# A change to a kernel

A Trainium2 kernel in Tile. Each change is traced through the code before it is run; then its result is given, and at the end why.

## The inputs

From the reference program:

~~~python
D_MODEL = 1024
BATCH = 1
SEQ = 256
DEPTH = 1
GRID_W = 64
CTX_LEN = 256
EPS = 1e-6
S5_WIDTH = D_MODEL
S5_GROUP = 16
S5_GROUPS = S5_WIDTH // S5_GROUP
S5_STATE = 64
S5_DT_MIN = 1e-3
S5_DT_MAX = 1e-1
SSD_WIDTH = 2 * D_MODEL
SSD_HEADDIM = 64
SSD_HEADS = SSD_WIDTH // SSD_HEADDIM
SSD_GROUPS = 8
SSD_HPG = SSD_HEADS // SSD_GROUPS
SSD_STATE = 128
SSD_CONV = 5
SSD_CHUNK = 128
SSD_CONV_DIM = SSD_WIDTH + 2 * SSD_GROUPS * SSD_STATE
SSD_DT_MIN = 1e-3
SSD_DT_MAX = 1e-1
IN_STATE_COLS = S5_WIDTH + SSD_CONV_DIM + 2 * SSD_HEADS
IN_COLS = IN_STATE_COLS + SSD_WIDTH + 2 * D_MODEL
IN_SPLITS = (S5_WIDTH, S5_WIDTH + SSD_CONV_DIM, IN_STATE_COLS, IN_STATE_COLS + SSD_WIDTH, IN_STATE_COLS + SSD_WIDTH + D_MODEL)
N_EXPERTS = 32
TOP_K = 4
D_EXPERT = D_MODEL
SWIGLU_ALPHA = 1.702
SWIGLU_LIMIT = 7.0
MOE_BLOCK = 128
kernel_name = 'hybrid_s5_ssd_moe_dit_block'
~~~

The reference program's inputs, by name, type and shape:

~~~text
x: float32 [1, 256, 1024]
c: float32 [1, 1024]
ctx: float32 [1, 256, 1024]
c_ctx: float32 [1024]
ada_w: float32 [1, 1024, 6144]
ada_b: float32 [1, 6144]
norm_mix_w: float32 [1, 1024]
w_in: float32 [1, 1024, 9280]
s5_lam_re: float32 [1, 2, 64, 64]
s5_lam_im: float32 [1, 2, 64, 64]
s5_log_dt: float32 [1, 2, 64]
s5_b_re: float32 [1, 2, 64, 64, 16]
s5_b_im: float32 [1, 2, 64, 64, 16]
s5_c_re: float32 [1, 2, 64, 16, 64]
s5_c_im: float32 [1, 2, 64, 16, 64]
s5_d: float32 [1, 1024]
s5_glu_w: float32 [1, 1024, 1024]
s5_glu_b: float32 [1, 1024]
ssd_conv_w: float32 [1, 5, 4096]
ssd_conv_b: float32 [1, 4096]
ssd_dt_bias: float32 [1, 2, 32]
ssd_a_log: float32 [1, 2, 32]
ssd_d: float32 [1, 32]
ssd_norm_w: float32 [1, 2048]
w_branch_a: float32 [1, 1024, 1024]
w_branch_b: float32 [1, 2048, 1024]
w_out: float32 [1, 1024, 1024]
norm_ffn_w: float32 [1, 1024]
router_w: float32 [1, 1024, 32]
router_b: float32 [1, 32]
moe_w_gate: float32 [1, 32, 1024, 1024]
moe_b_gate: float32 [1, 32, 1024]
moe_w_up: float32 [1, 32, 1024, 1024]
moe_b_up: float32 [1, 32, 1024]
moe_w_down: float32 [1, 32, 1024, 1024]
moe_b_down: float32 [1, 32, 1024]
final_norm_w: float32 [1024]
~~~

## The kernel

This version passes the check below. Parts that the changes do not touch are left out, as marked.

~~~python
import math
from contextlib import ExitStack
import concourse.bass as bass
import concourse.tile as tile
from concourse import mybir
from concourse.masks import make_identity
F32 = mybir.dt.float32
F32R = mybir.dt.float32r
BF16 = mybir.dt.bfloat16
I32 = mybir.dt.int32
U32 = mybir.dt.uint32
AF = mybir.ActivationFunctionType
ALU = mybir.AluOpType
ET = mybir.EngineType
PSUM = bass.MemoryType.PSUM
DRAM = bass.MemoryType.DRAM
P = 128
D = 1024
KD = D // P
NTOK = 256
EPS = 1e-6
NE = 32
NG = 8
CAP = 64
LATER = 11
DOWN = 0, 1, 4, 5, 2, 3, 6, 7
NBW = 12, 5
START, SHARE = 0, .15
NW, NH = 4, 6
LOOK = 2
LATE = 6
WARM = 4
S5POS = 0, 1, 3, 5
PRIO = dict(gemm=-0.5, conv=-1, prep=-0.5, out=-0.2, decay=0, vgen=-0.2, states=-0.5, wgen=0, tables=0.5, other=-0.5)
PACE = dict(prep=1, out=1, decay=3, vgen=1, states=1, wgen=2, tables=1)
NEAR = 260
BUFS = dict(xtok=1, bt=1, cv=2, back=2, xl=2)
ISSUE = 60
def bcast(ap, axis, n):
    a = ap.unsqueeze(axis)
    shape = list(a.shape)
    shape[axis] = n
    return a.to_broadcast(shape)
def build(tc, I, out):
# ... lines 45 to 48 left out
    const = es.enter_context(tc.tile_pool(name="const", bufs=1))
    dram = es.enter_context(tc.tile_pool(name="dram", bufs=1, space=DRAM))
    ident = const.tile([P, P], F32, name="ident")
    make_identity(nc, ident)
    ones = const.tile([P, P], F32, name="ones")
    pool.memset(ones, 1.0)
    def tri(name, base, cm, step, t=None):
        t = const.tile([P, P], F32, name=name) if t is None else t
        pool.affine_select(out=t, in_=ones, compare_op=ALU.is_ge, fill=0.0, base=base,
                           pattern=[[step, P]], channel_multiplier=cm)
        return t
    triUL = const.tile([P, 2, P], F32, name="triUL")
# ... lines 61 to 64 left out
    epsc = const.tile([P, 1], F32, name="epsc")
    dve.memset(epsc, EPS)
    halfpi = const.tile([P, 1], F32, name="halfpi")
    dve.memset(halfpi, math.pi / 2)
    md = dram.tile([2, 4, 512], F32, name="md")
    def modrow(dst, v):
        act.dma_start(dst, md.rearrange("h j n -> (h j) n")[2 * v:2 * v + 2].rearrange("a n -> (a n)").partition_broadcast(P))
    keep = es.enter_context(tc.tile_pool(name="keep", bufs=1))
    late = ExitStack()
    L = late.enter_context(tc.tile_pool(name="late", bufs=1))
    W = late.enter_context(tc.tile_pool(name="wstream", bufs=NW))
    H = late.enter_context(tc.tile_pool(name="whi", bufs=NH))
    ps = late.enter_context(tc.tile_pool(name="ps", bufs=1, space=PSUM))
    front = ExitStack()
    F = front.enter_context(tc.tile_pool(name="front", bufs=1, side="right"))
    def mm_ps(name="mm"):
        return ps.tile([P, 512], F32, tag="mm", name=name, bufs=2)
    def aux_ps(name="aux"):
        return ps.tile([P, 512], F32, tag="aux", name=name, bufs=2)
    def s5_ps(name="s5"):
        return ps.tile([P, 512], F32, tag="s5", name=name, bufs=2)
    def y_ps(name="yps"):
        return ps.tile([P, 512], F32, tag=name, name=name, bufs=1)
    cc = F.tile([P, 2, KD], F32, name="cc")
    sp.dma_start(cc, I["ccol"])
    xall = [F.tile([P, D], F32, tag=("R", "et", "rt", "et")[t], name="xall", bufs=1 + t % 2) for t in range(4)]
    for t in range(4):
        act.dma_start(xall[t], (I["xp"], I["ctx"])[t // 2][t % 2 * P:t % 2 * P + P, :])
    s5p = F.tile([P, 3, 64], F32, tag="cv3", name="s5p", bufs=BUFS["cv"])
    sp.dma_start(s5p, I["s5p"])
    def param(shape, src, name):
        t = F.tile(shape, F32, name=name)
        pool.dma_start(t, src)
        return t
    adab1 = param([P, 16], I["adab1"], "adab1")
    nmw = param([P, KD], I["nmw"], "nmw")
    wdt = F.tile([P, KD, 64], F32, tag="cv0", name="wdt", bufs=BUFS["cv"])
    pool.dma_start(wdt, I["wdt"])
    arow = F.tile([P, 64], F32, tag="cv1", name="arow", bufs=BUFS["cv"])
    pool.dma_start(arow, I["alog"].partition_broadcast(P))
    dtb = F.tile([P, 64], F32, tag="cv2", name="dtb", bufs=BUFS["cv"])
# ... lines 106 to 111 left out
    glub = L.tile([P, 8], F32, name="glub")
    pool.dma_start(glub, I["glub"])
    s5b = L.tile([P, 2, 64, 16], F32, tag="l8a", name="s5b")
    pool.dma_start(s5b, I["s5b"])
    sil = F.tile([P, 2, KD], F32, name="sil")
    act.activation(sil, cc, AF.Silu)
    scl = F.tile([P, KD, 32], F32, name="scl")
    dve.tensor_copy(scl[:, :, 0:16], bcast(sil[:, 0, :], 2, 16))
    dve.tensor_copy(scl[:, :, 16:32], bcast(sil[:, 1, :], 2, 16))
    ss = F.tile([P, 4], F32, name="ss")
    for t in range(4):
        junk = F.tile([P, D], F32, tag="xw1", name="junk")
        act.activation(junk, xall[t], AF.Square, accum_out=ss[:, t:t + 1])
    rstd = F.tile([P, 4], F32, name="rstd")
    act.activation(rstd, ss, AF.Sqrt, scale=1.0 / D, bias=epsc)
# ... lines 127 to 129 left out
    xT = L.tile([P, KD, 512], F32, tag="ybT", name="xT")
# ... lines 131 to 135 left out
    uh = [keep.tile([P, 4, 512], F32R, tag=f"uh{i}", name=f"uh{i}") for i in range(2)]
    ul = [(keep, L)[i].tile([P, 4, 512], F32R, tag=f"ul{i}", name=f"ul{i}") for i in range(2)]
    s5 = {}
    def s5_discretise():
        lr, li, ld = s5p[:, 0, :], s5p[:, 1, :], s5p[:, 2, :]
        n = [0]
        both = F.tile([P, 32, 64], F32, tag="Y", name="s5small")
        E, small = both[:, 0:18].rearrange("p (a k) g -> p a k g", a=2), both[:, 18:32]
        def t():
            n[0] += 1
            return small[:, n[0] - 1, :]
# ... lines 147 to 155 left out
        act.activation(th, x, AF.Tanh, scale=0.5)
        r8 = F.tile([P, 64], F32, name="r8")
        act.activation(r8, x, AF.Exp, scale=8.0)
        MAGIC = 12582912.0
# ... lines 160 to 170 left out
        act.activation(sn, y, AF.Sin, scale=0.5)
        act.activation(ab, y, AF.Abs, scale=0.5)
        act.activation(cs, ab, AF.Sin, scale=-1.0, bias=halfpi)
        em = ex
        mask = F.tile([P, 64], I32, tag="rot", name="s5mask", bufs=2)
# ... lines 176 to 202 left out
        fri = F.tile([P, 2, 64], F32, tag="adab", name="s5f")
# ... lines 204 to 214 left out
        tw = F.tile([P, 4, 64], F32, tag="dg", name="s5tw")
        def cmul(o0, o1, a0, a1, b, nb):
            w = tw[:, :nb, :]
            ar, ai = E[:, 0, a0:a1, :], E[:, 1, a0:a1, :]
            br, bi = bcast(E[:, 0, b, :], 1, nb), bcast(E[:, 1, b, :], 1, nb)
            dve.tensor_mul(w, ai, bi)
            dve.tensor_mul(E[:, 0, o0:o1, :], ar, br)
            dve.tensor_sub(E[:, 0, o0:o1, :], E[:, 0, o0:o1, :], w)
            dve.tensor_mul(w, ai, br)
            dve.tensor_mul(E[:, 1, o0:o1, :], ar, bi)
            dve.tensor_add(E[:, 1, o0:o1, :], E[:, 1, o0:o1, :], w)
# ... lines 226 to 228 left out
        EP = L.tile([P, 2, 9, 64], F32, name="EP")
        pool.tensor_copy(EP[0:64], E[0:64])
        pool.tensor_copy(EP[64:128], E[64:128, :, ::-1, :])
        root = F.tile([P, 2, 64], F32, name="root")
        c_, s_ = cosy, sy
# ... lines 234 to 239 left out
        s5.update(EP=EP, r8=r8, root=root, f=(fr, fi), w=tw.rearrange("p a b -> p (a b)").rearrange("p (g h) -> p g h", h=16))
# ... lines 241 to 254 left out
    s5["Bb"] = F.tile([P, 2, 66, 16], F32, name="Bb")
    pool.memset(s5["Bb"][:, :, 64:66, :], 0.0)
    def warm(n, bank):
        for _ in range(n):
            tc.keep_in_program_order(pe.matmul(bank[:, 0:256], ident, triUL.rearrange("p a b -> p (a b)"), start=True, stop=True))
    def matvec(pe, dst, wt, c, k):
        for j in range(4):
            pe.matmul(dst[32 * j:32 * j + 32, c * P:(c + 1) * P], scl[:, k], wt[:, j * P:(j + 1) * P], start=(k == 0), stop=(k == KD - 1))
    def ada_tile(n):
        n %= NW + NH
        return W.tile([P, 512], F32, tag="w", name="ada") if n < NW else H.tile([P, 512], F32, tag="h", name="ada")
    modc = F.tile([P, 2, 2, KD], F32, name="modc")
    sc1 = F.tile([P, 2, KD], F32, name="sc1")
    m1, m1t = aux_ps(), aux_ps()
    for c in range(4):
# ... lines 270 to 273 left out
        r1 = F.tile([P, P], F32, tag="us", name="r1")
        act.copy(r1, m1[:, c * P:(c + 1) * P])
        pe.transpose(m1t[:, c * P:(c + 1) * P], r1, ident)
        k2 = slice(2 * c, 2 * c + 2)
        dve.tensor_tensor(modc[:, :, :, k2], m1t[:, c * P:(c + 1) * P].rearrange("p (s k w r) -> p w s k r", s=2, k=2, w=2)[:, :, :, :, 0],
                          bcast(adab1.rearrange("p (s k) -> p s k", s=2)[:, :, k2], 1, 2), op=ALU.add)
        dve.scalar_tensor_tensor(sc1[:, :, k2], modc[:, :, 1, k2], 1.0, bcast(nmw[:, k2], 1, 2), op0=ALU.add, op1=ALU.mult)
        for k in (2 * c, 2 * c + 1):
            h_, l_ = uh[k // 4][:, k % 4], ul[k // 4][:, k % 4]
            for wh in range(2):
                o = slice(wh * 256, wh * 256 + 256)
                a, b = sc1[:, wh, k:k + 1], modc[:, wh, 0, k:k + 1]
                act.activation(h_[:, o], xT[:, k, o], AF.Identity, scale=a, bias=b)
                dve.tensor_scalar(xT[:, k, o], xT[:, k, o], a, b, op0=ALU.mult, op1=ALU.add)
            dve.tensor_tensor(l_, xT[:, k], h_.bitcast(F32), op=ALU.subtract)
    def mm3(out, a, b, first, last):
        pe.matmul(out, a[0], b[0], start=first, stop=False)
        pe.matmul(out, a[0], b[1], start=False, stop=False)
        pe.matmul(out, a[1], b[0], start=False, stop=last)
    def split(src, lo):
        w = W.tile([P, 512], F32, tag="w", name="w")
        sp.dma_start(w, src)
        hi = H.tile([P, 512], F32R, tag="h", name="hi")
        act.copy(hi, w)
        low = H.tile([P, 512], F32R, tag="h", name="low")
        lo.tensor_tensor(low, w, hi.bitcast(F32), op=ALU.subtract)
        return hi, low
    U_dram = [dram.tile([P, 8, 64], F32, name=f"U{ct}") for ct in range(8)]
    def column(src, x, n, lo):
        pt = mm_ps()
        nk = src.shape[1]
        for k in range(nk):
            kk = k % 4
            if kk == 0:
                w = split(src[:, k:k + 4].rearrange("p k c -> p (k c)"), lo)
            mm3(pt[:, 0:n], [a[:, kk * P:(kk + 1) * P] for a in w], x(k), k == 0, k == nk - 1)
        return pt
    def ux(n):
        return lambda k: (uh[k // 4][:, k % 4, 0:n], ul[k // 4][:, k % 4, 0:n])
    id16 = F.tile([P, 16], F32, name="id16")
    for j in range(4):
        dve.tensor_copy(id16[32 * j:32 * j + 32, :], ident[32 * j:32 * j + 32, 32 * j:32 * j + 16])
    dsm = {}
    def ssd_dt():
        act.activation(arow, arow, AF.Exp)
        wdh = H.tile([P, KD, 64], F32R, tag="h", name="wdh")
        act.copy(wdh, wdt)
        wdl = H.tile([P, KD, 64], F32R, tag="h", name="wdl")
        dve.tensor_tensor(wdl, wdt, wdh.bitcast(F32), op=ALU.subtract)
        pd = aux_ps()
        for k in range(KD):
            mm3(pd[0:64], (wdh[:, k], wdl[:, k]), ux(512)(k), k == 0, k == KD - 1)
        dtr = F.tile([64, 512], F32, tag="Ut", name="dtr")
# ... lines 327 to 331 left out
        dtt = F.tile([P, 4, 4, 64], F32, tag="et", name="dtt", bufs=2)
        dtt = [dtt[:, i] for i in range(4)] + [F.tile([P, 4, 64], F32, tag="xtok", name="dtq", bufs=BUFS["xtok"])]
        def tt():
            n[0] += 1
            return dtt[n[0]]
        x, e, s_, s2, q = tt(), tt(), tt(), tt(), tt()
        dve.tensor_tensor(x, pt[:, 0:256].rearrange("p (t c) -> p t c", t=4), bcast(dtb, 1, 4), op=ALU.add)
        act.activation(e, x, AF.Abs)
        act.activation(e, e, AF.Exp, scale=-1.0)
        dve.tensor_scalar(s_, e, 2.0, None, op0=ALU.add)
        dve.reciprocal(s_, s_)
        dve.tensor_mul(s_, s_, e)
        dve.tensor_mul(s2, s_, s_)
        dve.tensor_scalar(q, s2, 1.0 / 15, None, op0=ALU.mult)
        for c_ in (13, 11, 9, 7, 5, 3):
            dve.scalar_tensor_tensor(q, q, 1.0 / c_, s2, op0=ALU.add, op1=ALU.mult)
        dve.scalar_tensor_tensor(q, q, 1.0, s_, op0=ALU.add, op1=ALU.mult)
        dve.tensor_scalar(x, x, 0.0, None, op0=ALU.max)
        dt = F.tile([P, 4, 64], F32, tag="dg", name="dt")
        dve.scalar_tensor_tensor(dt, q, 2.0, x, op0=ALU.mult, op1=ALU.add)
        dtA = F.tile([P, 4, 64], F32, tag="Cn", name="dtA")
        dve.scalar_tensor_tensor(dtA, dt, -1.0, bcast(arow, 1, 4), op0=ALU.mult, op1=ALU.mult)
        pr = aux_ps()
        pc = aux_ps()
        for c_ in range(2):
            for d_, tr in ((0, triU), (1, triL)):
                cols = slice(32 * d_, 32 * d_ + 32)
                pe.matmul(pr[cols, c_ * P:(c_ + 1) * P], dtA[:, c_, cols], tr, start=True, stop=True)
                pe.matmul(pc[:, c_ * 64 + 32 * d_:c_ * 64 + 32 * d_ + 32], tr, dtA[:, c_, cols], start=True, stop=True)
        arows = F.tile([64, 256], F32, tag="us", name="arows")
        act.copy(arows, pr[0:64, 0:256])
        acd = dram.tile([64, 256], F32, name="acd")
        act.dma_start(acd, arows)
        lnd = F.tile([P, 2, 64], F32, name="lnd")
        act.activation(lnd, dt[:, 0:2], AF.Ln)
        acs = F.tile([P, 2, 64], F32, name="acs")
        dve.tensor_tensor(acs, pc[:, 0:128].rearrange("p (c h) -> p c h", c=2), lnd, op=ALU.subtract)
        pw = aux_ps()
        f_, b_ = slice(0, 32), slice(32, 64)
        terms = [
            [(triLs, 2, f_), (ones, 3, f_)], [(triLs, 3, f_)],
# ... lines 373 to 376 left out
        for i, tl in enumerate(terms):
            for j, (m_, t_, cl) in enumerate(tl):
                pe.matmul(pw[:, 32 * i:32 * i + 32], m_, dtA[:, t_, cl], start=(j == 0), stop=(j == len(tl) - 1))
        wend = F.tile([P, 8, 32], F32, name="wend")
        act.activation(wend.rearrange("p a b -> p (a b)"), pw[:, 0:256], AF.Exp)
        for i, tk, cl in ((0, 2, f_), (1, 3, f_), (2, 2, b_), (3, 3, b_), (4, 0, f_), (5, 1, b_)):
            dve.tensor_mul(wend[:, i, :], wend[:, i, :], dt[:, tk, cl])
        dsm.update(lnd=lnd, acs=acs, wend=wend, acd=acd)
    ybT = L.tile([P, 16, 256], F32, tag="ybT", name="ybT")
    gate = {}
    pin = tc.keep_in_program_order
    def mixers():
        plan = Plan(nc)
        pe, dve, act, pool, sp = plan.pe, plan.dve, plan.act, plan.pool, plan.sp
        tile_, mark, slot = plan.tile, plan.mark, plan.slot
        EP, Bb, r8, root = s5["EP"], s5["Bb"], s5["r8"], s5["root"]
        lnd, wend, acs, acd = dsm["lnd"], dsm["wend"], dsm["acs"], dsm["acd"]
        cols = []
        def add(kind, src, n, *who):
            cols.append((kind, src, n, who))
        n = 0
        for g in range(NG):
# ... lines 399 to 408 left out
        def gemm():
            blocks = [(i, k) for i, c in enumerate(cols) for k in range(0, KD, 4)]
            seq, raw, cut = blocks, {}, {}
            def load(b):
                raw[b] = tile_(W, [P, 512], F32, "w", NW)
                i, k = b
                sp.dma_start(raw[b], cols[i][1][:, k:k + 4].rearrange("p k c -> p (k c)"))
            def parts_of(b):
# ... lines 417 to 422 left out
                low = tile_(H, [P, 512], F32R, "h", NH)
                lo.tensor_tensor(low, w, hi.bitcast(F32), op=ALU.subtract)
                cut[b] = hi, low
                n = seq.index(b) + NW
# ... lines 427 to 434 left out
            for n, b in enumerate(seq):
                if n + LOOK < len(seq):
                    yield from parts_of(seq[n + LOOK])
                i, k = b
                kind, src, w_, who = cols[i]
                if k == 0:
                    if i >= 2:
# ... lines 442 to 455 left out
        def take(*who):
            i = where[who]
            return i, acc[i], ("col", i)
        def modulations():
            sums = tile_(L, [P, 4, 512], F32, "l8a")
            ring = [sums[:, 0:2], tile_(F, [P, 2, 512], F32, "Toe")]
            for n in range(33):
# ... lines 463 to 480 left out
                for j in range(4):
                    o = slice(32 * j, 32 * j + 32)
                    sp.dma_start(bt[o], I["adab2"][h, j].partition_broadcast(32))
                yield "dve", bt, m2
# ... lines 485 to 488 left out
        def sigmoids():
            for v in (1, 0):
                n = 4 - 2 * v
                tags = ("xl", "xl", "mb", "mb") if v else ("bt", "l4a")
                for m in range(8):
                    yield "act", ("col", where["gate", v, m]), ("out", NG - 1), ("ymm", 3 * (1 - v)), AF.Sigmoid
                    if m % n == 0:
                        t_ = tile_(L, [P, n, 256], F32, tags[m // n], 1 + v)
                    i, pt, _ = take("gate", v, m)
                    gate[v, m] = t_[:, m % n]
                    act.activation(gate[v, m], pt[:, 0:256], AF.Sigmoid)
                    mark(("free", i))
# ... lines 501 to 534 left out
        Bd = [dram.tile([16, 4, 2, P], F32, name=f"Bd{n}") for n in range(16)]
        Ed = dram.tile([8, 64, 2, P], F32, name="Ed")
# ... lines 537 to 556 left out
        def vgen():
            for n in range(16):
# ... lines 559 to 561 left out
                B = tile_(F, [P, 4, 2, P], F32, "V")
                E = tile_(F, [P, 4, 2, P], F32, "vT")
# ... lines 564 to 582 left out
        def tables():
            for qt in range(4):
# ... lines 585 to 587 left out
                T = tile_(F, [P, 2, 16, 34], F32, "T")
                R = tile_(F, [P, 16, 64], F32, "R")
# ... lines 590 to 612 left out
        def states():
            for qt in range(4):
                yield "dve", ("T", qt)
                T, R = tabs.pop(qt)
                Y = tile_(F, [P, 2, 16, 64], F32, "Y")
# ... lines 618 to 654 left out
                S = tile_(L, [P, 2, 16, 32], F32, "l4a")
# ... lines 656 to 668 left out
        def outputs():
            for qt in range(4):
# ... lines 671 to 680 left out
                sd = dram.tile([32, 4, 4, 240], F32, name=f"strip{qt}")
                Wts = {}
                def gen(b):
# ... lines 684 to 690 left out
                    for j in range(4):
                        g = qt * 16 + 4 * j + b
                        o = slice(32 * j, 32 * j + 32)
                        for ri in range(2):
                            pe.matmul(pb[o, 0:P], Bb[64:128, ri, g:g + 2, :].rearrange("p g h -> p (g h)"),
# ... lines 696 to 700 left out
                    for part in range(2):
                        for j in range(4):
                            g = qt * 16 + 4 * j + b
                            o = slice(32 * j, 32 * j + 32)
                            for ri in range(2):
                                if part == 0:
# ... lines 707 to 716 left out
                def apply(b):
                    yield "pe", ("S", qt)
                    for ri in range(2):
                        for j in range(4):
                            pe.matmul(yb[32 * j:32 * j + 32, b * P:(b + 1) * P], Ss[qt][:, ri, 4 * j + b],
                                      Wts[b][:, ri, j].rearrange("p t h -> p (t h)"),
                                      start=(b == 0 and ri == 0), stop=False, skip_group_check=True)
# ... lines 724 to 738 left out
                for half in range(2):
# ... lines 740 to 746 left out
                    for b in range(2):
                        for j in range(4):
                            c_ = (2 * half + b) * P
                            pe.matmul(yb[32 * j:32 * j + 32, c_:c_ + P], Ul[:, j // 2, j % 2 * 4 + 2 * half + b, :], Toe[:, b, j, :],
                                      start=False, stop=(half == 1 and b == 1), skip_group_check=True)
                yield "act", yb
# ... lines 753 to 756 left out
                for t in range(8):
                    for r_ in range(2):
                        o = slice(64 * r_, 64 * r_ + 64)
                        pe.matmul(pt[o, t * 64:(t + 1) * 64], yc[:, t].rearrange("p b h -> p (b h)"),
                                  ident.rearrange("p (k r c) -> p r k c", k=2, r=2)[:, r_], start=True, stop=True)
# ... lines 762 to 765 left out
        def conv(first):
            for n in range(first, 4 * NG, 2):
# ... lines 768 to 773 left out
                o = tile_(F, [P, ns, 256], F32, f"cv{i}", BUFS["cv"])
                act.activation(o, pt, AF.Identity, scale=cw[:, ch, 2:3], bias=cbias[:, ch:ch + 1])
                for kk in (0, 1, 3, 4):
                    yield "dve", o
                    d_ = kk - 2
                    lo, hi = max(0, -d_), 256 - max(0, d_)
                    dve.scalar_tensor_tensor(o[:, :, lo:hi], pt[:, :, lo + d_:hi + d_], cw[:, ch, kk:kk + 1], o[:, :, lo:hi],
                                             op0=ALU.mult, op1=ALU.add)
                mark(("free", c))
# ... lines 783 to 786 left out
        def gates_z():
            for g in range(NG):
                for i in range(2):
                    yield ("act", ("col", where["ssd", g, 4 + i]), AF.Silu) + ((("out", g - BUFS["cv"]),) if g >= BUFS["cv"] else ())
                    if i == 0:
                        zt = cv[g, 4] = tile_(F, [P, 2, 256], F32, "zt", BUFS["cv"])
                    c, pt, _ = take("ssd", g, 4 + i)
                    act.activation(zt[:, i, :], pt[:, 0:256], AF.Silu)
                    mark(("free", c))
                mark(("z", g))
        dec = {}
        def decays():
            for n in range(2 * NG):
                g, d_ = n // 2, n % 2
                plan.at("decay", n / (2 * NG))
                yield ("sp", slot("rt", 1)) + ((("used", n - 1),) if n else ())
                rt = tile_(F, [P, 4, 256], F32, "rt")
                sp.dma_start(rt, acd[32 * d_ + 4 * g:32 * d_ + 4 * g + 4, :].partition_broadcast(P))
                et = tile_(F, [P, 4, 256], F32, "et", 2)
                for h in range(4):
                    yield "dve", rt
                    for c_ in range(2):
                        hh = 32 * d_ + 4 * g + h
                        dve.tensor_scalar(et[:, h, c_ * P:(c_ + 1) * P], rt[:, h, c_ * P:(c_ + 1) * P],
                                          acs[:, c_, hh:hh + 1], lnd[:, c_, hh:hh + 1], op0=ALU.subtract, op1=ALU.min)
                yield "act", et, AF.Exp
                act.activation(et, et, AF.Exp)
                act.activation(rt, rt, AF.Exp)
                yield "pool", rt, ("cv", g, 3)
                pool.tensor_tensor(rt, rt, bcast(cv[g, 3][:, 0], 1, 4), op=ALU.mult)
                dec[n] = rt, et
                mark(("dec", n))
        def aux():
            return tile_(ps, [P, 512], F32, "aux", 2, True)
        ready = {}
        def prep():
            for g in range(NG):
                plan.at("prep", g / NG)
                h4 = slice(4 * g, 4 * g + 4)
                def scale(dst, src, i):
                    dve.tensor_tensor(dst.rearrange("p a (h c) -> p a h c", h=4), src.rearrange("p a (h c) -> p a h c", h=4),
                                      bcast(wend[:, i:i + 2, h4], 3, 64), op=ALU.mult)
                def tokens(s_):
                    px = aux()
                    for c_ in range(2):
                        for i in range(2):
                            pe.transpose(px[:, c_ * 256 + i * P:c_ * 256 + (i + 1) * P], cv[g, i][:, s_, c_ * P:(c_ + 1) * P], ident)
                    return px.rearrange("p (c x) -> p c x", c=2)
                yield ("pe", slot("aux", 2), ("cv", g, 0), ("cv", g, 1)) + ((("out", g - BUFS["back"]),) if g >= BUFS["back"] else ())
                px = tokens(1)
                yield "dve", px
                xw = tile_(F, [P, 4, 256], F32, "xw1")
                scale(xw[:, 0:2], px, 0)
                yield "dve", px
                scale(xw[:, 2:4], px, 2)
                yield "pe", slot("aux", 2), ("cv", g, 2)
                BT = cv[g, 2]
# ... lines 844 to 850 left out
                CT = cv[g, 3]
                pcb = aux()
                for c_ in range(2):
                    pe.matmul(pcb[:, c_ * P:(c_ + 1) * P], BT[:, 0, c_ * P:(c_ + 1) * P], CT[:, 0, c_ * P:(c_ + 1) * P], start=True, stop=True)
                yield "dve", pcb
                cbm = tile_(L, [P, 2, 2, P], F32, "xl", BUFS["xl"])
                dve.tensor_tensor(cbm, bcast(pcb[:, 0:256].rearrange("p (c l) -> p c l", c=2), 1, 2), bcast(triUL, 2, 2), op=ALU.mult)
                yield "pe", slot("aux", 2), cv[g, 0]
                px = tokens(0)
# ... lines 860 to 863 left out
                pS = aux()
                for d_ in range(2):
                    for c_ in range(2):
                        pe.matmul(pS[:, d_ * 256:(d_ + 1) * 256], Btok[:, 2 + c_], xw[:, 2 * d_ + c_], start=(c_ == 0), stop=(c_ == 1))
                yield "dve", pS
                xw0 = tile_(F, [P, 2, 256], F32, "xw1")
                scale(xw0, px, 4)
                yield "act", pS
                pv = tile_(L, [P, 2, 2, 256], F32, "bt", BUFS["bt"])
                act.copy(pv[:, :, 0, :], pS.rearrange("p (d c) -> p d c", d=2))
                yield "pe", slot("aux", 2), xw0
                pL = aux()
                for c_ in range(2):
                    pe.matmul(pL[:, c_ * 256:(c_ + 1) * 256], Btok[:, c_], xw0[:, c_], start=True, stop=True)
                yield "dve", pv
                scale(pv[:, :, 1], pv[:, :, 0], 6)
                yield "dve", pL
                dve.tensor_add(pv[:, :, 1], pv[:, :, 1], pL.rearrange("p (d c) -> p d c", d=2))
                ready[g] = xtok, cbm, pv
                mark(("prep", g))
        def ssd():
            for g in range(NG):
                plan.at("out", g / NG)
                yield "dve", ("prep", g), slot("yps", 1)
                xtok, cbm, pv = ready.pop(g)
                py = tile_(ps, [P, 512], F32, "yps", 1, True)
                for d_ in range(2):
                    yield "dve", ("dec", 2 * g + d_), cbm
                    rt, et = dec.pop(2 * g + d_)
                    for c_ in range(2):
                        ev = et[:, :, c_ * P:(c_ + 1) * P]
                        yield "dve",
                        dve.tensor_tensor(ev, ev, bcast(cbm[:, d_, c_], 1, 4), op=ALU.mult)
                    for m_ in range(2):
                        yield "pe", et, rt, pv
                        for i in range(2):
                            for c_ in range(2):
                                cl = slice(c_ * P, (c_ + 1) * P)
                                for hh in range(2):
                                    h = 2 * i + hh
                                    if m_ == 0:
                                        lhs, rhs = xtok[:, c_, 64 * h:64 * h + 64], et[:, h, cl]
                                    else:
                                        lhs, rhs = pv[:, d_, (c_ if d_ == 0 else 1 - c_), 64 * h:64 * h + 64], rt[:, h, cl]
                                    pe.matmul(py[64 * hh:64 * hh + 64, i * 256 + c_ * P:i * 256 + (c_ + 1) * P], lhs, rhs,
                                              start=(d_ == 0 and m_ == 0 and i == 0 and c_ == 0), stop=(d_ == 1 and m_ == 1),
                                              skip_group_check=True)
                    mark(("used", 2 * g + d_))
                yield "dve", py
                yv = tile_(L, [P, 2, 256], F32, "mb", 2)
# ... lines 914 to 927 left out
                rs = tile_(F, [P, 2], F32, "rs", 2)
                act.activation(rs, pn[:, 0:2], AF.Sqrt, scale=1.0 / 256, bias=epsc)
                yield "dve", rs
                dve.reciprocal(rs, rs)
                dg = tile_(F, [P, 2, P], F32, "dg")
                dve.tensor_tensor(dg, bcast(ident, 1, 2), bcast(rs, 2, P), op=ALU.mult)
                yield "pe", slot("aux", 2), dg
                pn = aux()[:, 0:256]
# ... lines 936 to 962 left out
    def parts(name, tags, src):
        if len(tags) > 1:
            h_, l_ = ((L if tags[i] == "ul1" else keep).tile([P, 8, 256], F32R, tag=tags[i], name=name + "hl"[i]) for i in range(2))
        else:
            both = L.tile([P, 2, 8, 256], F32R, tag=tags[0], name=name)
            h_, l_ = both[:, 0], both[:, 1]
        for i in range(4):
            o = slice(2 * i, 2 * i + 2)
            act.copy(h_[:, o], src[:, o])
            dve.tensor_tensor(l_[:, o], src[:, o], h_[:, o].bitcast(F32), op=ALU.subtract)
        return lambda k: (h_[:, k], l_[:, k])
    front.close()
    keep2 = es.enter_context(tc.tile_pool(name="keep2", bufs=1, side="right", reuse_waits="tile"))
    bst = [keep2.tile([96, D], BF16, name=f"bst{i}") for i in range(2)]
    oneh = keep2.tile([96, NE], BF16, name="oneh")
    BW = es.enter_context(tc.tile_pool(name="moew", bufs=NBW[0], side="right", reuse_waits="tile"))
    experts = Loads(nc, I, BW, 2048)
    steps = [0]
    def paced(n):
        steps[0] += n
        experts.until(1, min(int(max(0, steps[0] - START) * SHARE), NBW[0]), tc)
    yx = parts("y", ("uh0", "uh1"), yT)
    yah = keep.tile([P, 8, 256], F32R, tag="ul0", name="yah")
    yal = L.tile([P, 8, 256], F32R, tag="ul1", name="yal")
    for m in range(8):
        pt = column(I["glu"][m], yx, 256, lo_late)
        if m % 2 == 0:
            sgs = L.tile([P, 2, 256], F32, tag="EP", name="sg")
        sg = sgs[:, m % 2]
        paced(2)
        act.activation(sg, pt[:, 0:256], AF.Sigmoid, bias=glub[:, m:m + 1])
        dve.tensor_mul(sg, yT[:, m], sg)
        act.copy(yah[:, m], sg)
        dve.tensor_tensor(yal[:, m], sg, yah[:, m].bitcast(F32), op=ALU.subtract)
    mT = L.tile([P, 8, 256], F32, tag="l8a", name="mT")
    for m in range(8):
# ... lines 999 to 1005 left out
    for i in range(2):
        bt = L.tile([96, D], F32, tag="bt", name="mbias", bufs=BUFS["bt"])
# ... lines 1008 to 1010 left out
        for s_ in (1, 2):
            o = slice(32 * s_, 96) if s_ == 2 else slice(0, 96)
            pool.tensor_tensor(bt[o], bt[o], bst[i][o], op=ALU.subtract)
            for q_ in range(s_, 3):
# ... lines 1015 to 1017 left out
    R = side.enter_context(tc.tile_pool(name="side", bufs=1, side="right", reuse_waits="tile"))
    nfw = L.tile([P, D], F32, tag="bt", name="nfw", bufs=BUFS["bt"])
    act.dma_start(nfw, I["nfw"].partition_broadcast(P))
    wsc = L.tile([P, D], F32, tag="EP", name="wsc")
    modrow(wsc, 2)
    dve.scalar_tensor_tensor(wsc, wsc, 1.0, nfw, op0=ALU.add, op1=ALU.mult)
    iot = keep2.tile([P, NTOK], F32, name="iot")
    pool.iota(iot, pattern=[[1, NTOK]], base=0, channel_multiplier=0, allow_small_or_imprecise_dtypes=True)
    shc = R.tile([P, KD], F32, name="shc")
    act.dma_start(shc, md.rearrange("h j n -> (h j) n")[2:4].rearrange("a (b p) -> p (a b)", p=P))
    rw = R.tile([P, KD, NE], F32, name="rw")
    act.dma_start(rw, I["rw"])
    rb = R.tile([P, NE], F32, name="rb")
# ... lines 1031 to 1042 left out
    tail = L.tile([P, 6, 256], F32, tag="l8a", name="tail")
    shf, hwT = tail[:, 0:4].rearrange("p a b -> p (a b)"), tail[:, 4:6]
    modrow(shf, 1)
    h2 = keep.tile([P, 2, D], F32, tag="uh0", name="h2")
    hw = L.tile([P, 2, D], F32, tag="ul1", name="hw")
    rr = R.tile([P, 2], F32, name="rr")
    sq = R.tile([P, 2, 4], F32, name="sq")
    pin(act.activation(rr, epsc.to_broadcast([P, 2]), AF.Sqrt))
    pl = y_ps("yps")
    gm = L.tile([P, D], F32, tag="l4a", name="gm")
    modrow(gm, 0)
    for h in range(4):
# ... lines 1055 to 1057 left out
        xlat = L.tile([P, 2, 256], F32, tag="xl", name="xlat", bufs=2)
# ... lines 1059 to 1078 left out
    v8 = R.tile([P, 2, 8], F32, name="v8")
    i8 = R.tile([P, 2, 8], U32, name="i8")
    i8f = R.tile([P, 2, 8], F32, name="i8f")
    sel = R.tile([P, 3, NE], F32, name="sel")
    oh = R.tile([P, 2, 4, NE], F32, name="oh")
    gate = keep2.tile([P, 2, NE], F32, name="gate")
    posm = keep2.tile([P, 2, NE], F32, name="posm")
    pos3 = keep2.tile([P, 2, NE // 2, 3], F32, name="pos3")
    cnt = keep2.tile([1, NE], I32, name="cnt")
    xp = keep.tile([P, 2, 2, D], BF16, tag="uh1", name="xp")
    xq = keep.tile([P, 2, D], F32, tag="ul0", name="xq")
    xp, gf = [xp[:, 0], xp[:, 1], xq[:, 0].bitcast(BF16).rearrange("p (t d) -> p t d", t=2)], xq[:, 1]
    def half(t, i):
        return slice(None), t, slice(512 * i, 512 * i + 512)
    def normed(t, i):
        o = half(t, i)
        pin(dve.scalar_tensor_tensor(hw[o], hw[o], rr[:, t:t + 1], shf[:, o[2]], op0=ALU.mult, op1=ALU.add))
        act.copy(xp[0][o], hw[o])
    def rest(t, i, eng):
        o = half(t, i)
        pin(eng.tensor_tensor(hw[o], hw[o], xp[0][o], op=ALU.subtract))
        act.copy(xp[1][o], hw[o])
    def last(t, i, eng):
        o = half(t, i)
        pin(eng.tensor_tensor(xp[2][o], hw[o], xp[1][o], op=ALU.subtract))
# ... lines 1104 to 1109 left out
    lg = R.tile([P, 2, NE], F32, name="lg")
# ... lines 1111 to 1133 left out
    first = keep2.tile([P, 2, 3, CAP], BF16, name="first")
# ... lines 1135 to 1144 left out
    ge = R.tile([P, 2, 4], F32, name="ge")
    nm = R.tile([P, 2], F32, name="nm")
    sm = R.tile([P, 2], F32, name="sm")
# ... lines 1148 to 1153 left out
    dve.tensor_tensor(oh, oh, bcast(ge, 3, NE), op=ALU.mult)
# ... lines 1155 to 1157 left out
    gparts = keep2.tile([P, 2, 3, NE], BF16, name="gparts")
# ... lines 1159 to 1162 left out
    identb = keep2.tile([P, P], BF16, name="identb")
# ... lines 1164 to 1167 left out
    M = es.enter_context(tc.tile_pool(name="moe", bufs=1, reuse_waits="tile"))
    experts.more = es.enter_context(tc.tile_pool(name="moew2", bufs=NBW[1], reuse_waits="tile"))
    moe(tc, I, out, M, ident, epsc, gf, h2, xp, iot, posm, pos3, gate, gparts, identb, cnt, first, oneh, bst, experts, warm)
    es.close()
class Plan:
    SETS = {AF.Silu: 1, AF.Exp: 2, AF.Sqrt: 3, AF.Sigmoid: 4, AF.Gelu_apprx_tanh: 5}
    def __init__(self, nc):
        self.clock = dict.fromkeys(("pe", "dve", "act", "pool", "sp", "dma"), 0.0)
        self.ready, self.base, self.used, self.slots, self.psum = {}, {}, {}, {}, set()
        self.last, self.table, self.streams, self.writer, self.pos = 0.0, 0, [], {}, {}
        self.pe, self.dve, self.act, self.pool, self.sp = (
            Planned(self, name, eng) for name, eng in
            (("pe", nc.tensor), ("dve", nc.vector), ("act", nc.scalar), ("pool", nc.gpsimd), ("sp", nc.sync)))
    def tile(self, pool, shape, dt, tag, bufs=1, psum=False):
        t = pool.tile(shape, dt, tag=tag, name=tag, bufs=bufs)
        self.ready[t.name] = self.base[t.name] = self.slot(tag, bufs)
        self.slots.setdefault(tag, []).append(t.name)
        if psum:
            self.psum.add(t.name)
        return t
    def slot(self, tag, bufs):
        of = self.slots.get(tag, [])
        return self.used.get(of[-bufs], 0.0) if len(of) >= bufs else 0.0
    def mark(self, name):
        self.ready[name] = self.last
    def add(self, stream, prio):
        self.streams.append((prio, stream))
# ... lines 1195 to 1224 left out
    def at(self, name, fraction):
        self.pos[name] = fraction
    def rank(self, e):
        name = e[0]
        return PRIO[name] + PACE.get(name, 0) * (self.pos.get(name, 0) - self.pos.get("gemm", 0))
def key(x):
    return getattr(x, "tensor", x).name
class Planned:
    def __init__(self, plan, name, eng):
        self.plan, self.name, self.eng = plan, name, eng
# ... lines 1235 to 1280 left out
class Shared:
    def __init__(self, M, pst):
        self.M, self.pst, self.got, self.banks = M, pst, {}, {}
    def sb(self, tag, cols, bufs=1, dt=F32):
        if tag not in self.got:
            self.got[tag] = self.M.tile([P, cols], dt, tag=tag, name=tag, bufs=bufs)
        return self.got[tag]
    def renew(self, *tags):
        self.banks = {}
        for tag in tags:
            self.got.pop(tag, None)
    def ps(self, key, tag, bufs):
        if key not in self.banks:
            self.banks[key] = self.pst(tag, bufs)
        return self.banks[key]
def moe(tc, I, out, M, ident, epsc, gf, h2, xp, iot, posm, pos3, gate, gparts, identb, cnt, first, oneh, bst, load, warm):
# ... lines 1297 to 1299 left out
    ps = es.enter_context(tc.tile_pool(name="moeps", bufs=1, space=PSUM, reuse_waits="tile"))
    def pst(tag, bufs):
        return ps.tile([P, 512], F32, tag=tag, name="p_" + tag, bufs=bufs)
    wts = load.wts
    def order(ins, after):
        tc.add_manual_dep(ins, after.ins.name,
                          mybir.DependencyInfo(mybir.DependencyClass.NoSync, mybir.DependencyReason.DATA), reason="order")
    def gemm(dst, e, i, lhs, c, after=None):
# ... lines 1308 to 1320 left out
    def gated(pg, g_, s_):
        dve.tensor_scalar(g_, pg, 7.0, None, op0=ALU.min)
        sg = act.activation(s_, g_, AF.Sigmoid, scale=1.702)
        dve.tensor_mul(g_, g_, s_)
        return sg
    def swiglu(pu, g_, u_):
        dve.tensor_scalar(u_, pu, -7.0, 7.0, op0=ALU.max, op1=ALU.min)
        return dve.scalar_tensor_tensor(u_, u_, 1.0, g_, op0=ALU.add, op1=ALU.mult)
    class Pair:
        def __init__(self, e0):
            self.e0 = e0
            self.S = first
            if e0:
                self.S = M.tile([P, 2, 3, CAP], BF16, tag="S", name="S", bufs=2)
                pin(dve.tensor_tensor(self.S, bcast(bcast(iot[:, 0:CAP], 1, 3), 1, 2), bcast(pos3[:, :, e0 // 2], 3, CAP), op=ALU.is_equal))
        def gather(self, half):
            if half == 0:
                self.Xe = M.tile([P, KD, P], F32, tag="xe", name="xe", bufs=2)
            pt = self.pt = pst("ty"[half], 2)
            for k in range(4):
                n = 0
                for x in xp:
                    for t in range(2):
                        mm = pin(pe.matmul(pt[:, k * P:(k + 1) * P], x[:, t, (4 * half + k) * P:(4 * half + k + 1) * P],
                                           self.S[:, t, 0:2].rearrange("p j s -> p (j s)"), start=(n == 0), stop=(n == 5)))
                        n += 1
            return mm
        def gathered(self, half):
            return pin(act.copy(self.Xe[:, 4 * half:4 * half + 4].rearrange("p k s -> p (k s)"), self.pt))
        def slots(self):
            pt = pst("t", 2)
            for o in range(2):
                for t in range(2):
                    pin(pe.matmul(pt[:, (2 * o + t) * P:(2 * o + t + 1) * P], self.at(t, o), identb, start=True, stop=True))
            self.ST = M.tile([P, 2, 2, P], F32R, tag="ST", name="ST", bufs=2)
            act.copy(self.ST.rearrange("p o t c -> p (o t c)"), pt)
        def at(self, t, o):
            return self.S[:, t, o:o + 2].rearrange("p j s -> p (j s)")
        def gates(self):
            e0 = self.e0
            pg = pst("t", 2)
            for o in range(2):
                for t in range(2):
                    pin(pe.matmul(pg[:, 6 * o:6 * o + 6], self.at(t, o), gparts[:, t, :, e0:e0 + 2], start=(t == 0), stop=(t == 1)))
            self.gs = M.tile([P, 2, 2], F32, tag="gs", name="gs", bufs=2)
            pin(dve.tensor_reduce(self.gs, pg[:, 0:12].rearrange("p (o q j) -> p o j q", o=2, q=3), axis=mybir.AxisListType.X, op=ALU.add))
            self.hi = M.tile([P, 2, 512], F32R, tag="yh", name="yh")
            self.low = M.tile([P, 2, 512], F32R, tag="ye", name="ye")
        def inner(self, j, after):
            e = self.e0 + j
            pg, pu = pst("gu", 2), pst("gu", 2)
            def xe(k):
                return self.Xe[:, k, j * CAP:(j + 1) * CAP]
            g_, s_, u_ = (M.tile([P, 512], F32, tag=n, name=n) for n in ("ag", "as", "au"))
# ... lines 1375 to 1381 left out
        def outer(self, j, other=None):
# ... lines 1383 to 1385 left out
            aT = M.tile([P, 4, 2, CAP], F32, tag="aT", name="aT")
# ... lines 1387 to 1406 left out
        def scale(self, j):
            w = M.tile([P, 512], F32, tag="as", name="yw")
            for nh in range(2):
                rows = slice(64 * (nh ^ j), 64 * (nh ^ j) + 64)
                dve.scalar_tensor_tensor(w[rows], self.py[rows], self.gs[rows, nh, j:j + 1], gf[rows, 512 * nh:512 * nh + 512],
                                         op0=ALU.mult, op1=ALU.mult)
                act.copy(self.hi[rows, nh], w[rows])
                dve.tensor_tensor(self.low[rows, nh], w[rows], self.hi[rows, nh].bitcast(F32), op=ALU.subtract)
        def scatter(self, t, tag):
            self.pc = [pst(tag, 2) for nh in range(2)]
            for nh, pc in enumerate(self.pc):
                for n, part in enumerate((self.hi, self.low)):
                    pin(pe.matmul(pc, self.ST[:, nh, t], part[:, nh], start=(n == 0), stop=(n == 1)))
        def scattered(self, t):
            for nh, pc in enumerate(self.pc):
                ya = h2[:, t, 512 * nh:512 * nh + 512]
                pin(dve.tensor_add(ya, ya, pc))
    def extra_in(e, base, c, T):
# ... lines 1425 to 1427 left out
        S = T.sb("oS", 128, dt=BF16).rearrange("p (t s) -> p t s", t=2)[:, :, 0:c]
# ... lines 1429 to 1457 left out
        ST = T.sb("oST", 256)
# ... lines 1459 to 1471 left out
        py = T.ps("t0", "t", 2)
# ... lines 1473 to 1489 left out
    def beyond(e, n, rest, T):
        if rest:
            base, c = rest[0]
            with tc.If(n > base, label=f"more{e}" if base == CAP and e else None):
                extra_in(e, base, c, T)
                extra_out(e, c, T)
                beyond(e, n, rest[1:], T)
# ... lines 1497 to 1503 left out
    def biases(bd):
# ... lines 1505 to 1507 left out
        gT = M.tile([NE, 256], F32, tag="ag", name="gT")
        act.copy(gT, pt[0:NE, 0:256])
        for t in range(2):
            for i in range(2):
# ... lines 1512 to 1514 left out
                w = M.tile([P, 512], F32, tag="as", name="bw")
# ... lines 1516 to 1518 left out
    def count(e):
        block = nc.cur_bb.bb.instructions
        start = len(block)
        n = nc.values_load(cnt[0:1, e:e + 1], engines=engs, min_val=0, max_val=NTOK)
        for ins in block[start:]:
            for b in behind:
                if ins.engine == b.ins.engine:
                    order(ins, b)
        return n
    def hint(e, after):
        block = nc.cur_bb.bb.instructions
        start = len(block)
        tc.mark_branch_hint_location(f"more{e}", "LikelyTaken", engines=[ET.PE])
        for ins in block[start:]:
            order(ins, after)
    for e in range(NE):
# ... lines 1535 to 1541 left out
        T = Shared(M, pst)
# ... lines 1543 to 1545 left out
        before = this
# ... lines 1547 to 1561 left out
        if e == LATER:
            bd = [M.tile([P, 512], F32, tag=t, name="bd") for t in ("oaT", "oxu")]
# ... lines 1564 to 1566 left out
    ss = M.tile([P, 2, 2], F32, name="oss")
    act.activation(ss[:, 0], pair.hi[:, 0, 0:2].bitcast(F32), AF.Sqrt, scale=0.0, bias=epsc)
    fnw = M.tile([P, D], F32, tag="xe", name="fnw", bufs=2)
    act.dma_start(fnw, I["fnw"].partition_broadcast(P))
    halves = [slice(0, 512), slice(512, 1024)]
    junk = M.tile([P, D], F32, tag="xe", name="junk", bufs=2)
# ... lines 1573 to 1579 left out
        act.activation(r, r, AF.Sqrt, scale=1.0 / D, bias=epsc)
# ... lines 1581 to 1585 left out
class Loads:
    def __init__(self, nc, I, BW, unit):
        self.nc, self.I, self.BW, self.unit = nc, I, BW, unit
        self.wts, self.n = {}, 0
        self.per = KD * D // unit
        down = list(dict.fromkeys(k * D // unit for k in DOWN))
        self.order = [(e, i, u) for e in range(NE) for i in range(3) for u in (down if i == 2 else range(self.per))]
    def until(self, e, ahead, behind=None):
        while self.n < min(3 * self.per * (e - 1) + ahead, len(self.order)):
            e_, i, u = self.order[self.n]
            self.n += 1
            pool = self.BW if (self.n - 1) % sum(NBW) < NBW[0] else self.more
            w = pool.tile([P, self.unit], F32, tag="w", name="mw")
            src = self.I[("mg", "mu", "md")[i]][e_].rearrange("p k n -> p (k n)")
            load = self.nc.sync.dma_start(w, src[:, u * self.unit:(u + 1) * self.unit])
            if behind:
                behind.keep_in_program_order(load)
            self.wts[e_, i, u] = w
def layout(inp):
    import numpy as np
    def c(a):
        return np.ascontiguousarray(a)
    A = {}
# ... lines 1609 to 1621 left out
    def tiles(cols):
        return wi[:, :, cols].reshape(KD, P, -1, P).transpose(2, 1, 0, 3)
# ... lines 1624 to 1633 left out
    def q(a):
        return a.transpose(0, 2, 1).reshape(P, 64)
# ... lines 1636 to 1647 left out
    def wtile(w, nk, cols):
        return c(w.reshape(nk, P, -1, cols).transpose(2, 1, 0, 3))
# ... lines 1650 to 1662 left out
def kernel(**inputs):
# ... lines 1664 to 1668 left out
    I = {k[3:]: nc.dram_tensor(k, v.shape, mybir.dt.from_np(v.dtype), kind="ExternalInput").ap()
         for k, v in arrays.items()}
    out = nc.dram_tensor("out", (NTOK, D), F32, kind="ExternalOutput").ap()
# ... lines 1672 to 1677 left out
~~~

## The check

Each version is built for the chip and then run in the instruction-level simulator with its race detector on. The run must end, and the outputs must be finite and agree with the reference within bounds. A version can fail by a data race, a semaphore race, a deadlock, NaN or inf, wrong values, a read of memory that it has not written, or a refusal by the build. The simulator fills memory that was never written with NaN and refuses most reads of bytes that still belong to an earlier tile. Tile gives a tile its slot at its first write; tiles of one tag take their slots in the order in which the code first writes them, while other ready work may be reordered; a deadlock over slots is found when the kernel is built. The race detector takes semaphore waits and drains, with what follows from them, as order. Queue order serves between TensorE's matmuls and transposes, except in the row-tile case below; on another engine it does not order a compute instruction's write after an earlier compute instruction's read, whatever the distance. It also counts as data races, when nothing orders them, two engines on one PSUM bank and 32-partition quadrant, reads included; two matmuls from different row tiles of one tiling mode into one bank and quadrant; and two Pool instructions in which different Q7 cores both read or both write the same 16 partitions, the cores being counted from each operand's start partition. A wait on an engine's compute instruction covers its earlier compute instructions. Most reads of SBUF or PSUM bytes last written under another tensor's name are refused, padding included.

## Change 1, to the kernel above

~~~diff
--- before.py
+++ after.py
@@ -362,10 +362,11 @@
         act.copy(arows, pr[0:64, 0:256])
         acd = dram.tile([64, 256], F32, name="acd")
         act.dma_start(acd, arows)
-        lnd = F.tile([P, 2, 64], F32, name="lnd")
-        act.activation(lnd, dt[:, 0:2], AF.Ln)
         acs = F.tile([P, 2, 64], F32, name="acs")
-        dve.tensor_tensor(acs, pc[:, 0:128].rearrange("p (c h) -> p c h", c=2), lnd, op=ALU.subtract)
+        act.activation(acs, dt[:, 0:2], AF.Ln)
+        dve.tensor_tensor(acs, acs, pc[:, 0:128].rearrange("p (c h) -> p c h", c=2), op=ALU.subtract)
+        dtl = F.tile([P, 2, 64], F32, name="dtl")
+        dve.tensor_copy(dtl, dt[:, 0:2])
         pw = aux_ps()
         f_, b_ = slice(0, 32), slice(32, 64)
         terms = [
@@ -381,7 +382,7 @@
         act.activation(wend.rearrange("p a b -> p (a b)"), pw[:, 0:256], AF.Exp)
         for i, tk, cl in ((0, 2, f_), (1, 3, f_), (2, 2, b_), (3, 3, b_), (4, 0, f_), (5, 1, b_)):
             dve.tensor_mul(wend[:, i, :], wend[:, i, :], dt[:, tk, cl])
-        dsm.update(lnd=lnd, acs=acs, wend=wend, acd=acd)
+        dsm.update(dtl=dtl, acs=acs, wend=wend, acd=acd)
     ybT = L.tile([P, 16, 256], F32, tag="ybT", name="ybT")
     gate = {}
     pin = tc.keep_in_program_order
@@ -390,7 +391,7 @@
         pe, dve, act, pool, sp = plan.pe, plan.dve, plan.act, plan.pool, plan.sp
         tile_, mark, slot = plan.tile, plan.mark, plan.slot
         EP, Bb, r8, root = s5["EP"], s5["Bb"], s5["r8"], s5["root"]
-        lnd, wend, acs, acd = dsm["lnd"], dsm["wend"], dsm["acs"], dsm["acd"]
+        dtl, wend, acs, acd = dsm["dtl"], dsm["wend"], dsm["acs"], dsm["acd"]
         cols = []
         def add(kind, src, n, *who):
             cols.append((kind, src, n, who))
@@ -803,14 +804,11 @@
                 rt = tile_(F, [P, 4, 256], F32, "rt")
                 sp.dma_start(rt, acd[32 * d_ + 4 * g:32 * d_ + 4 * g + 4, :].partition_broadcast(P))
                 et = tile_(F, [P, 4, 256], F32, "et", 2)
+                yield "act", rt, AF.Exp
                 for h in range(4):
-                    yield "dve", rt
                     for c_ in range(2):
                         hh = 32 * d_ + 4 * g + h
-                        dve.tensor_scalar(et[:, h, c_ * P:(c_ + 1) * P], rt[:, h, c_ * P:(c_ + 1) * P],
-                                          acs[:, c_, hh:hh + 1], lnd[:, c_, hh:hh + 1], op0=ALU.subtract, op1=ALU.min)
-                yield "act", et, AF.Exp
-                act.activation(et, et, AF.Exp)
+                        act.activation(et[:, h, c_ * P:(c_ + 1) * P], rt[:, h, c_ * P:(c_ + 1) * P], AF.Exp, bias=acs[:, c_, hh:hh + 1])
                 act.activation(rt, rt, AF.Exp)
                 yield "pool", rt, ("cv", g, 3)
                 pool.tensor_tensor(rt, rt, bcast(cv[g, 3][:, 0], 1, 4), op=ALU.mult)
@@ -890,10 +888,12 @@
                 for d_ in range(2):
                     yield "dve", ("dec", 2 * g + d_), cbm
                     rt, et = dec.pop(2 * g + d_)
-                    for c_ in range(2):
-                        ev = et[:, :, c_ * P:(c_ + 1) * P]
+                    for h in range(4):
                         yield "dve",
-                        dve.tensor_tensor(ev, ev, bcast(cbm[:, d_, c_], 1, 4), op=ALU.mult)
+                        for c_ in range(2):
+                            hh = 32 * d_ + 4 * g + h
+                            ev = et[:, h, c_ * P:(c_ + 1) * P]
+                            dve.scalar_tensor_tensor(ev, ev, dtl[:, c_, hh:hh + 1], cbm[:, d_, c_], op0=ALU.min, op1=ALU.mult)
                     for m_ in range(2):
                         yield "pe", et, rt, pv
                         for i in range(2):
~~~

### Trace

1. The hunks, in order.
 - `ssd_dt`: the tile `lnd` goes. `acs` [P,2,64] first takes `Ln` of `dt[:, 0:2]`, then has the cumulative sum in `pc` subtracted from it. A new F tile `dtl` [P,2,64] copies `dt[:, 0:2]`.
 - `dsm.update` and the unpacking in `mixers`: `dtl` replaces `lnd`.
 - `decays`: eight DVE `tensor_scalar` instructions (subtract, then min) and one in-place Exp over `et` become eight ACT Exps that read `rt` and write `et`, with bias `acs[:, c_, hh:hh+1]`. The `yield "dve", rt` turns and `yield "act", et, AF.Exp` become `yield "act", rt, AF.Exp`.
 - `ssd`: two `tensor_tensor` multiplies over four heads become eight `scalar_tensor_tensor` instructions, `(et min dtl) * cbm`.

2. Space. `lnd` took 2·64·4 = 512 bytes per partition in F, and `dtl` takes the same. Both are untagged with their own name. Growth is zero.

3. Who writes `acs` before its reads? `act.activation(acs, dt[:, 0:2], AF.Ln)` fills all 128 columns. `dve.tensor_tensor(acs, acs, pc[:, 0:128]..., op=ALU.subtract)` then rewrites them in place. Tile tracks the ACT to DVE dependency through the tile `acs`. Only one tensor input is in PSUM, which VectorE allows. Shapes are [P,2,64] on all three operands.

4. Who writes `dtl`? `dve.tensor_copy(dtl, dt[:, 0:2])` covers it fully. `dt` has tag "dg" and is written by the `2.0 * q + x` instruction before. The later `dg` tile of `ssd` takes that slot only after the readers of `dt`, and the copy is now one of them. `wend` reads `dt` later still, so the copy does not prolong its life beyond the existing reader.

5. Is the sign of the bias right? Before, `acs = cs - ln dt`, and `rt - acs = a_l - cs_s + ln dt_s`. Now `acs = ln dt - cs`, and ACT computes `func(scale*in + bias)`, so `rt + acs` is the same number. Before the clamp both versions have the same argument. The old clamp gave `exp(min(z, ln dt)) = min(exp z, dt)`, and the new code takes `min(exp z, dt)` in `ssd`. In exact arithmetic the two agree.

6. Index trips in `decays`. For n=0: g=0, d_=0, and hh runs 0..3. For n=9: g=4, d_=1, and hh = 32+16+h = 48..51. For n=15: g=7, d_=1, and hh = 60..63. Each bias is [128,1] and each slice of `rt` and `et` is [128,128]. In `ssd`, the pair (g, d_) uses `hh = 32 * d_ + 4 * g + h`, and `dec.pop(2 * g + d_)` returns the matching tile. `cbm[:, d_, c_]` is [128,128] from a [P,2,2,P] tile. All match.

7. Is the new `scalar_tensor_tensor` legal? The two tensor inputs `ev` and `cbm` are SBUF, fp32 and start at partition 0; the scalar is an fp32 [P,1] at partition 0 as well. The quadrant hazard between two SBUF inputs does not arise. The exact in-place output equals the first input, and tensor-tensor forms have no 2-port mode here.

8. Does dropping the DVE turns lose a wait? The removed block had DVE wait for the DMA into `rt` and ACT wait for the DVE writes of `et`. Now ACT reads `rt` directly after `sp.dma_start(rt, ...)`, and Tile makes ACT wait on that DMA. The following `act.activation(rt, rt, AF.Exp)` overwrites what the eight Exps read: a write after reads on one engine. Queue order alone would not serve. Tile records WAR dependencies from access history and emits the semaphores, and no critical section encloses this code. The Pool multiply of `rt` then depends on the ACT write.

9. Could the slots deadlock? `et` has two bufs and `rt` one. For n=2, `et` reuses the slot of n=0, and the `yield` requires `("used", 1)`, marked after the matmuls of n=1, which follow those of n=0 in `ssd`. Thus the matmuls reading the old `et` are issued before the new first write. The first write moves from DVE to ACT but stays in the same code order. ACT waits on PE work already in the program. The body of the planner's `when` and `run` is left out; the tuple form `"act", tile, AF.Exp` was already used with `et`.

10. Do the DVE multiplies come after the Exp? `yield "dve", ("dec", 2 * g + d_), cbm` precedes them, and the tile dependency on `et` orders ACT before DVE. The four heads cover both chunks, so all 1024 columns are multiplied before `yield "pe", et, rt, pv`.

11. What range does Exp now see? Previously the argument was clamped to `ln dt`, so the result never exceeded dt. Now `z = a_l - a_s + ln dt_s` is unclamped. The cumulative sum falls along the chunk for the forward direction because `dtA` is `dt * -exp(alog)`. In the masked triangle, l < s, so z is positive. At l=0, s=127 it is the sum of 127 values of dt·|A|, plus ln dt. The backward direction mirrors this.

12. How large can it be? fp32 exp overflows above about 88.7. A mean dt·|A| above roughly 0.72 suffices, allowing 2.3 to 3 for ln dt. `SSD_DT_MAX = 1e-1` bounds the dt that the bias aims at, and the projection can raise a token's dt further. The distribution of `alog` is not printed. If |A| spans 1 to 16, as is customary for this kind of layer, dt near 0.1 gives up to 1.6 per token and a z near 200. Among 64 head and direction columns some would probably pass 88.7.

13. Does that inf reach the result? `min(inf, dt)` gives dt, and `cbm` is zero in that triangle through `triUL`, so the product is 0. No `inf * 0` is formed, because the min comes first. The final numbers would be right. Yet `et` itself holds inf as the output of an ACT instruction, a value which the former order of min and Exp could never produce. The check names NaN or inf as a failure of its own besides wrong values; whether every intermediate is tested is not stated in the printed lines.

14. Could `rt` overflow as well? `rt` holds non-positive cumulative sums, so its own Exp stays at most 1. The unmasked triangle of `et` has z ≤ ln dt apart from rounding, and the min trims that.

15. Weighing. Ordering, slots, shapes and the algebra close. The one changed property is the range of the intermediate `et`: the clamp that kept Exp below dt now comes after it. The forecast is that some head with large dt·|A| overflows to inf in the masked triangle and the run is stopped for a non-finite value on the way. The doubt lies in the unseen range of `alog` and in whether an intermediate inf is refused. If either fails to hold, the version passes, because the min in `scalar_tensor_tensor` removes the inf before the multiply.

Verdict before the run: it produces NaN or inf (chance of passing: 40 in 100).

### Result

The version produced NaN or inf.

~~~text
NonfiniteError: dt.float32@rt_723_set:[[1024, 128], [1, 128]]_acted has 6734 nonfinite elements, 41.10107421875%
~~~

## Trying a fix

Steps 11 to 13 found this: in the masked triangle the bias Exp overflows before `ssd` takes the min. The message names the activation of a [128,128] slice of `rt`: 6734 of 16384 elements, 41.10%. The argument has to be bounded before Exp.

~~~diff
--- before.py
+++ after.py
@@ -364,6 +364,5 @@
         act.dma_start(acd, arows)
         acs = F.tile([P, 2, 64], F32, name="acs")
-        act.activation(acs, dt[:, 0:2], AF.Ln)
-        dve.tensor_tensor(acs, acs, pc[:, 0:128].rearrange("p (c h) -> p c h", c=2), op=ALU.subtract)
+        dve.tensor_copy(acs, pc[:, 0:128].rearrange("p (c h) -> p c h", c=2))
         dtl = F.tile([P, 2, 64], F32, name="dtl")
         dve.tensor_copy(dtl, dt[:, 0:2])
@@ -809,5 +808,6 @@
                     for c_ in range(2):
                         hh = 32 * d_ + 4 * g + h
-                        act.activation(et[:, h, c_ * P:(c_ + 1) * P], rt[:, h, c_ * P:(c_ + 1) * P], AF.Exp, bias=acs[:, c_, hh:hh + 1])
+                        act.activation(et[:, h, c_ * P:(c_ + 1) * P], rt[:, h, c_ * P:(c_ + 1) * P], AF.Relu, scale=-1.0, bias=acs[:, c_, hh:hh + 1])
+                act.activation(et, et, AF.Exp, scale=-1.0)
                 act.activation(rt, rt, AF.Exp)
                 yield "pool", rt, ("cv", g, 3)
@@ -894,5 +894,5 @@
                             hh = 32 * d_ + 4 * g + h
                             ev = et[:, h, c_ * P:(c_ + 1) * P]
-                            dve.scalar_tensor_tensor(ev, ev, dtl[:, c_, hh:hh + 1], cbm[:, d_, c_], op0=ALU.min, op1=ALU.mult)
+                            dve.scalar_tensor_tensor(ev, ev, dtl[:, c_, hh:hh + 1], cbm[:, d_, c_], op0=ALU.mult, op1=ALU.mult)
                     for m_ in range(2):
                         yield "pe", et, rt, pv
~~~

`Relu(acs - rt)` is finite and at least 0, so Exp of its negative stays within 0 and 1. Multiplying by `dtl` restores dt where `cbm` is nonzero. No tile is added, and the decays stay on ACT. The risks are the new function `Relu` in the left-out planner, one more ACT pass over `et`, and a race or wrong value that the stop hid; all look small. Chance of passing: 86 in 100.

The patched version passed the check.

The pass confirms that `Relu(acs - rt)` bounds Exp and that the left-out planner takes `Relu`; the patched version was not run on a chip. The patch cures the fault: no inf is formed. It gives up the single Exp per slice that took ln dt in its bias, and the min in `ssd`, for one more ACT instruction over `et`. The three hunks were tested only together.

## Why change 1 failed

The deciding rule is the stated check, NaN or inf on the way; the run shows that it covers intermediates. The kernel before the change was protected by `op1=ALU.min` with `lnd` before Exp. On a chip (not run) harm is unlikely: `op0=ALU.min` with `dtl` precedes `op1=ALU.mult`, so inf, or any other result above dt, would become dt, then 0 under the mask. The argument here is finite, and the Trainium skill's page "ScalarE activation tables: per-element evaluation and per-set limits" has a finite argument at or above the high threshold evaluated by the function's high saturation cubic.

The trace in hindsight. The forecast was right. Steps 11 to 13 decided it. Step 11 is false in "so z is positive": only a_l − cs_s is positive there; ln dt_s can make z negative near the diagonal. The range in step 12, "If |A| spans 1 to 16", was a guess, as `alog` is not printed. The nonfinite count matches about 115 to 116 diagonals, so for that head, if the decay is even, overflow starts about 12 tokens apart, likely some 7 per token, well above the 1.6 of step 12. The result settles both doubts: the range is large enough, and an intermediate inf is refused. The failing run stopped at the value and left the wait steps open; the patched version keeps the turns and slots of `decays` and `ssd` and passed, which bears out steps 8 to 10.

To carry over. When a clamp is moved from before an Exp to after it, make sure that the Exp's argument cannot reach overflow, over masked elements too, since a later min and a zero mask do not stop the intermediate from becoming inf, which this check refuses.
